# A change to a kernel

A Trainium2 kernel in Tile for eight cores. Each change is traced through the code before it is run; then its result is given, and at the end why.

## The inputs

From the reference program:

~~~python
D_MODEL = 1024
BATCH = 1
SEQ = 512
DEPTH = 2
NSA_HEADS = 8
NSA_HEAD_DIM = 64
NSA_KV_HEADS = 2
NSA_GROUP = NSA_HEADS // NSA_KV_HEADS
NSA_WIDTH = NSA_HEADS * NSA_HEAD_DIM
KV_WIDTH = NSA_KV_HEADS * NSA_HEAD_DIM
CMP_LEN = 32
CMP_STRIDE = 16
CMP_HIDDEN = 256
SLC_LEN = 64
SLC_TOPN = 16
WINDOW = 512
Q_BLOCK = 128
RET_HEADS = 4
RET_HEAD_DIM = 128
RET_WIDTH = RET_HEADS * RET_HEAD_DIM
RET_CHUNK = 128
MEM_LEN = 256
MEM_HEADS = 4
MEM_HEAD_DIM = D_MODEL // MEM_HEADS
D_FF = 2816
EPS = 1e-6
NEG = -1e30
IN_SIZES = (NSA_WIDTH,
            KV_WIDTH, KV_WIDTH,
            KV_WIDTH, KV_WIDTH,
            KV_WIDTH, KV_WIDTH,
            NSA_HEADS * 3,
            RET_WIDTH, RET_WIDTH, RET_WIDTH, RET_WIDTH)
IN_WIDTH = sum(IN_SIZES)
IN_OFFSETS = tuple(int(o) for o in np.cumsum(IN_SIZES)[:-1])
kernel_name = "hymba_nsa_retention_macaron"
~~~

The reference program's inputs, by name, type and shape, before any split over the cores:

~~~text
x: bfloat16 [1, 512, 1024]
mem: bfloat16 [1, 256, 1024]
ffn1_pre_g: bfloat16 [2, 1024]
ffn1_w_gate: bfloat16 [2, 1024, 2816]
ffn1_w_up: bfloat16 [2, 1024, 2816]
ffn1_w_down: bfloat16 [2, 2816, 1024]
ffn1_post_g: bfloat16 [2, 1024]
mix_pre_g: bfloat16 [2, 1024]
w_in: bfloat16 [2, 1024, 3352]
cmp_pe: bfloat16 [2, 2, 32, 64]
cmp_w1: bfloat16 [2, 2, 2048, 256]
cmp_w2: bfloat16 [2, 2, 256, 64]
nsa_out_g: bfloat16 [2, 512]
ret_gn_g: bfloat16 [2, 512]
w_out: bfloat16 [2, 1024, 1024]
mix_post_g: bfloat16 [2, 1024]
xa_pre_g: bfloat16 [2, 1024]
xa_mem_g: bfloat16 [2, 1024]
xa_wq: bfloat16 [2, 1024, 1024]
xa_wk: bfloat16 [2, 1024, 1024]
xa_wv: bfloat16 [2, 1024, 1024]
xa_wo: bfloat16 [2, 1024, 1024]
xa_post_g: bfloat16 [2, 1024]
ffn2_pre_g: bfloat16 [2, 1024]
ffn2_w_gate: bfloat16 [2, 1024, 2816]
ffn2_w_up: bfloat16 [2, 1024, 2816]
ffn2_w_down: bfloat16 [2, 2816, 1024]
ffn2_post_g: bfloat16 [2, 1024]
~~~

## The kernel

This version passes the check below. Parts that the changes do not touch are left out, as marked.

~~~python
import numpy as np
import ml_dtypes
import concourse.bass as bass
from concourse import mybir
BF = mybir.dt.bfloat16
F32 = mybir.dt.float32
HF = mybir.dt.float16
ACT = mybir.ActivationFunctionType
ALU = mybir.AluOpType
AX = mybir.AxisListType
SH = ("core_a", "core_b", "hbm")
GROUPS = [list(range(8))]
D = 1024
FFC = 352
# ... lines 15 to 20 stand in the diff
    spec = {}
    for f in ("ffn1", "ffn2"):
        spec[f + "_w_gate"] = (None, None, SH)
        spec[f + "_w_up"] = (None, None, SH)
        spec[f + "_w_down"] = (None, SH, None)
    spec["xa_wk"] = (None, None, SH)
    spec["xa_wv"] = (None, None, SH)
    return spec
def _constants():
    p = np.arange(128)
    ident = np.eye(128)
    sel = np.zeros((2, 128, 32))
    for i in range(2):
        for q in range(128):
            sel[i, q, i * 16 + q % 16] = 1.0
    tri = np.where(p[None, :] <= p[:, None], 0.0, NEG)
    cm = np.zeros((128, 4, 32))
    for t in range(4):
# ... lines 39 to 67 stand in the diff
        _Kernel(tc, ins, outs, es).run()
class _Kernel:
    def __init__(self, tc, ins, outs, es):
        self.tc, self.nc, self.ins, self.outs = tc, tc.nc, ins, outs
        self.cp = es.enter_context(tc.sbuf_pool(name="const", bufs=1))
        self.wp = es.enter_context(tc.sbuf_pool(name="wts", bufs=1))
        self.ap = es.enter_context(tc.sbuf_pool(name="act", bufs=2))
        self.sp = es.enter_context(tc.sbuf_pool(name="small", bufs=4))
        self.pm = es.enter_context(tc.psum_pool(name="pm", bufs=4))
        self.pa = es.enter_context(tc.psum_pool(name="pa", bufs=4))
        self.uid = 0
    def n(self, s):
        self.uid += 1
        return f"{s}{self.uid}"
    def mmps(self):
        return self.pm.tile([128, 512], F32, name=self.n("mm"), tag="mm")
    def atps(self):
        return self.pa.tile([128, 512], F32, name=self.n("at"), tag="at")
    def allgather(self, dst, src, pat, stream=None):
        with self.tc.collective(replica_groups=GROUPS, shared_outs=[dst], sems=1, stream=stream) as cc:
            (recv,) = cc.sems
            inc = cc.remote_dma_broadcast_einops(dst, src, remote_sem=recv, repeat=pat)
            cc.wait_inc(recv, inc, acquire=[dst])
    def alltoall(self, dst, src, pat, stream=None, sizes=None):
        with self.tc.collective(replica_groups=GROUPS, shared_outs=[dst], sems=1, stream=stream) as cc:
            (recv,) = cc.sems
            inc = cc.remote_dma_broadcast_einops(dst, src, remote_sem=recv, rearrange=pat, sizes=sizes)
# ... lines 95 to 184 stand in the diff
        wd = self.wp.tile([128, 3, D], BF, name=self.n("wd"), tag="wd", bufs=2)
# ... lines 186 to 196 stand in the diff
        wf = self.wp.tile([128, 8, 576], BF, name=self.n("wf"), tag="wf", bufs=1)
        wv = self.wp.tile([128, 8, 259], BF, name=self.n("wv"), tag="wv", bufs=1)
        src = self.ins["w_in"][l].rearrange("(k p) n -> p k n", p=128)
# ... lines 200 to 206 stand in the diff
        ld(wf[:, :, 192:256], g4 * 64 + OFF_KC, 64)
        ld(wf[:, :, 256:320], g4 * 64 + OFF_VC, 64)
        ld(wf[:, :, 320:448], h2 * 128 + OFF_QR, 128)
        ld(wf[:, :, 448:576], h2 * 128 + OFF_KR, 128)
        ld(wv[:, :, 0:64], g4 * 64 + OFF_VS, 64)
        ld(wv[:, :, 64:128], g4 * 64 + OFF_VW, 64)
        ld(wv[:, :, 128:192], pid * 64 + OFF_VR, 64)
        ld(wv[:, :, 192:256], pid * 64 + OFF_GR, 64)
        ld(wv[:, :, 256:259], pid * 3 + OFF_G, 3)
        return wf, wv
    def load_cmp(self, l):
        nc, ins = self.nc, self.ins
        w1, w2 = [], []
        pe = self.wp.tile([128, 2, 16], BF, name=self.n("pe"), tag="pe", bufs=1)
        for kv in range(2):
# ... lines 222 to 234 stand in the diff
        bias = self.wp.tile([128, 4], F32, name=self.n("cbias"), tag="cbias", bufs=1)
        ps = self.atps()
        for kv in range(2):
            for ht in range(2):
                o = kv * 2 + ht
                for j in range(16):
                    nc.tensor.matmul(
                        ps[:, o : o + 1], w1[kv][:, j, ht * 128 : ht * 128 + 128], pe[:, kv, j : j + 1],
                        start=(j == 0), stop=(j == 15))
        nc.vector.tensor_copy(bias[:], ps[:, 0:4])
        return w1, w2, bias
    def load_sq(self, nm, l):
        nc = self.nc
        w = self.wp.tile([128, 8, D], BF, name=self.n(nm), tag=nm, bufs=1)
        if nm == "w_out":
# ... lines 250 to 261 stand in the diff
        v = self.sp.tile([128, w], F32, name=self.n("v"), tag="rs_v")
        nc.vector.tensor_scalar(v[:], ss, inv_n, eps, op0=ALU.mult, op1=ALU.add)
        nc.gpsimd.tensor_tensor(out, v[:], self.mh.to_broadcast([128, w]), op=ALU.pow)
    def rows_rstd(self, src, eps):
        nc = self.nc
        junk = self.ap.tile([128, 256], BF, name=self.n("junk"), tag="junk", bufs=1)
        ss = self.sp.tile([128, 1], F32, name=self.n("ss"), tag="ss")
        nc.scalar.activation(junk[:], src, ACT.Square, accum_out=ss[:])
        ps = self.atps()
        nc.tensor.matmul(ps[:, 0:1], self.m4, ss[:], start=True, stop=True)
        r = self.sp.tile([128, 1], F32, name=self.n("r"), tag="rr")
        self.rsqrt(r[:], ps[:, 0:1], 1.0 / D, eps)
        return r
# ... lines 275 to 281 stand in the diff
        nc = self.nc
        r = self.rows_rstd(self.x[c][:], EPS)
        xb = self.ap.tile([128, 256], HF, name=self.n("xnb"), tag="xnb")
        nc.scalar.activation(xb[:], self.x[c][:], ACT.Copy)
        dg = self.ap.tile([128, 128], HF, name=self.n("dg"), tag="dg")
        nc.vector.tensor_scalar_mul(dg[:], self.ident, r[:])
        ps = self.atps()
        for ft in range(2):
            nc.tensor.matmul(ps[:, ft * 128 : ft * 128 + 128], xb[:, ft * 128 : ft * 128 + 128], dg[:], start=True, stop=True)
        hT = self.ap.tile([128, 8, 32], HF, name=self.n("hT"), tag="hT")
        k = self.gcol[gname, l]
        pv = ps[:, 0:256].rearrange("p (f q t) -> p f q t", f=2, q=4)
        hv = hT[:].rearrange("p (q f) t -> p f q t", f=2)
        gv = self.gT[:, k : k + 8].rearrange("p (q f) -> p f q", f=2)
        for f in range(2):
            nc.vector.tensor_tensor(hv[:, f], pv[:, f], gv[:, f].unsqueeze(2).to_broadcast([128, 4, 32]), op=ALU.mult)
        return hT
    def gather_h(self, c, hT, nat=False):
        hall = self.ap.tile([128, 8, 8, 32], HF, name=self.n("hall"), tag=f"hall{c}", bufs=1)
        self.allgather(hall[:].rearrange("p r k t -> p r (k t)"), hT[:].rearrange("p k t -> p (k t)"), "R p f -> S p R f", stream=c)
        hv = hall[:].rearrange("p r k (i a) -> p k i r a", i=2)
        rhs = lambda kt: hv[:, kt]
        if not nat:
            return rhs, None
        hn = self.ap.tile([128, 8, 2, 128], HF, name=self.n("hnat"), tag="hnat", bufs=1)
        for i in range(2):
            eng = self.nc.vector if i == 0 else self.nc.gpsimd
            eng.tensor_copy(hn[:, :, i, :].rearrange("p k (r a) -> p k r a", a=16), hv[:, :, i])
        return rhs, lambda kt, i: hn[:, kt, i, :]
    def first_h(self, c):
        nc = self.nc
        hall = self.ap.tile([128, 8, 256], HF, name=self.n("hall0"), tag=f"hall{c}", bufs=1)
        k = self.gcol["ffn1_pre_g", 0]
        ss = self.sp.tile([128, 2], F32, name=self.n("ss0"), tag="ss0")
        for i in range(2):
            junk = self.ap.tile([128, D], BF, name=self.n("junk0"), tag="hnat", bufs=1)
            nc.scalar.activation(junk[:], self.xt[c][:, i, :], ACT.Square, accum_out=ss[:, i : i + 1])
        r = self.sp.tile([128, 2], F32, name=self.n("r0"), tag="r0")
        self.rsqrt(r[:], ss[:], 1.0 / D, EPS, w=2)
        for i in range(2):
            dg = self.ap.tile([128, 128], HF, name=self.n("dg"), tag="dg")
            nc.vector.tensor_scalar_mul(dg[:], self.ident, r[:, i : i + 1])
            for kb in range(2):
                ps = self.atps()
                for q in range(4):
                    kt = kb * 4 + q
                    nc.tensor.matmul(ps[:, q * 128 : q * 128 + 128], self.xt[c][:, i, kt * 128 : kt * 128 + 128], dg[:], start=True, stop=True)
                if kb == 0:
                    nc.vector.tensor_tensor(
                        hall[:, 0:4, i * 128 : i * 128 + 128], ps[:].rearrange("p (k t) -> p k t", k=4),
                        self.gT[:, k : k + 4].unsqueeze(2).to_broadcast([128, 4, 128]), op=ALU.mult)
                else:
                    for q in range(4):
                        nc.scalar.activation(hall[:, 4 + q, i * 128 : i * 128 + 128], ps[:, q * 128 : q * 128 + 128], ACT.Copy, scale=self.gT[:, k + 4 + q : k + 5 + q])
        return (lambda kt: hall[:, kt, :]), (lambda kt, i: hall[:, kt, i * 128 : i * 128 + 128])
    def ffn(self, c, h, w):
        nc = self.nc
        rhs, _ = h
        wg, wu, wd = w
# ... lines 341 to 354 left out
        for i in range(2):
            ys = self.ap.tile([128, D], BF, name=self.n("ys"), tag="ys", bufs=2)
# ... lines 357 to 368 left out
        ps = self.atps()
# ... lines 370 to 373 left out
    def mix_in(self, c, h, w):
# ... lines 375 to 397 left out
        gates = []
        osend = self.ap.tile([128, 2, 192], HF, name=self.n("osend"), tag="osend")
# ... lines 400 to 404 left out
            t = self.ap.tile([128, 67], F32, name=self.n("gt"), tag="gt")
# ... lines 406 to 415 left out
    def compress(self, c, w):
        nc = self.nc
        w1, w2, bias = w
        n0, nn = (0, 15) if c == 0 else (15, 16)
        ps = self.atps()
        for kv in range(2):
            src = self.kc2 if kv == 0 else self.vc2
            for ht in range(2):
                o = (kv * 2 + ht) * 16
                for j in range(16):
                    st = 2 * j + 16 * n0
                    nc.tensor.matmul(
                        ps[:, o : o + nn], w1[kv][:, j, ht * 128 : ht * 128 + 128],
                        src[:, st : st + 16 * (nn - 1) + 1 : 16], start=(j == 0), stop=(j == 15))
        pv = ps[:, 0:64].rearrange("p (o n) -> p o n", o=4)[:, :, 0:nn]
        xb = self.sp.tile([128, 4, 16], F32, name=self.n("cxb"), tag="cxb")
        nc.vector.tensor_tensor(xb[:, :, 0:nn], pv, bias[:].unsqueeze(2).to_broadcast([128, 4, nn]), op=ALU.add)
        t = self.sp.tile([128, 4, 16], F32, name=self.n("cxt"), tag="cxt")
        nc.scalar.activation(t[:, :, 0:nn], xb[:, :, 0:nn], ACT.Tanh, scale=0.5)
        nc.vector.scalar_tensor_tensor(self.hid[:, :, n0 : n0 + nn], t[:, :, 0:nn], 1.0, xb[:, :, 0:nn], op0=ALU.add, op1=ALU.mult)
        ps = self.atps()
        for ht in range(2):
            nc.tensor.matmul(ps[0:64, 0:nn], w2[0][:, ht, :], self.hid[:, ht, n0 : n0 + nn], start=(ht == 0), stop=(ht == 1))
        nc.scalar.activation(self.kcaug[0:64, n0 : n0 + nn], ps[0:64, 0:nn], ACT.Copy, scale=0.5)
        na = n0 + nn
        ps = self.atps()
        for ht in range(2):
            nc.tensor.matmul(ps[0:na, 0:64], self.hid[:, 2 + ht, 0:na], w2[1][:, ht, :], start=(ht == 0), stop=(ht == 1))
        vc = self.sp.tile([32, 64], HF, name=self.n("vcmp"), tag="vcmp")
        nc.scalar.activation(vc[0:na, :], ps[0:na, 0:64], ACT.Copy, scale=0.5)
        return vc
    def attend(self, t, i, osend, gate, vc):
# ... lines 448 to 470 left out
        cf = self.sp.tile([128, 3], F32, name=self.n("cf"), tag="cf")
# ... lines 472 to 474 left out
        ps = self.atps()
# ... lines 476 to 479 left out
        PT = []
# ... lines 481 to 484 left out
            pt = self.ap.tile([128, 128 if b == 0 else 512], HF, name=self.n("PT"), tag=f"PT{b}")
# ... lines 486 to 500 left out
        for b in (1, 2):
            for kt in range(t + 1):
                nc.tensor.matmul(po[:, 0:64], PT[b][:, kt * 128 : kt * 128 + 128], self.vv[:, kt, (b - 1) * 64 : b * 64], start=False, stop=(b == 2 and kt == t))
        nc.vector.tensor_copy(osend[:, i, 0:128], po[:, 0:128])
    def mix_out(self, c, l, osend, wout):
        nc = self.nc
        orv = self.ap.tile([128, 2, 192], HF, name=self.n("orv"), tag="orv")
        self.alltoall(orv[:].rearrange("p i f -> p (i f)"), osend[:].rearrange("p i f -> p (i f)"), "R (S a) f -> S (R a) f", stream=c)
        st = self.sp.tile([128, 3, 2], F32, name=self.n("st"), tag="st")
        junk = self.ap.tile([128, 64], BF, name=self.n("junk"), tag="junkm")
        for i in range(2):
            nc.scalar.activation(junk[:], orv[:, i, 0:64], ACT.Square, accum_out=st[:, 0, i : i + 1])
            nc.scalar.activation(junk[:], orv[:, i, 64:128], ACT.Square, accum_out=st[:, 1, i : i + 1])
        nc.vector.tensor_reduce(st[:, 2, :], orv[:, :, 64:128], axis=AX.X, op=ALU.add)
        ps = self.atps()
        nc.tensor.matmul(ps[:, 0:2], self.pav, st[:, 0, :], start=True, stop=True)
        nc.tensor.matmul(ps[:, 2:6], self.p2, st[:, 1:3, :].rearrange("p a b -> p (a b)"), start=True, stop=True)
        v = self.sp.tile([128, 4], F32, name=self.n("mv"), tag="mv")
        nc.vector.tensor_scalar(v[:, 0:2], ps[:, 0:2], 1.0 / 512, EPS, op0=ALU.mult, op1=ALU.add)
# ... lines 520 to 522 left out
        nc.vector.tensor_tensor(m2[:], mu[:], mu[:], op=ALU.mult)
        va = self.sp.tile([128, 2], F32, name=self.n("va"), tag="va")
        nc.vector.scalar_tensor_tensor(va[:], ps[:, 2:4], 1.0 / 128, m2[:], op0=ALU.mult, op1=ALU.subtract)
        nc.vector.tensor_scalar(v[:, 2:4], va[:], 0.0, EPS, op0=ALU.max, op1=ALU.add)
        r = self.sp.tile([128, 4], F32, name=self.n("mr"), tag="mr")
        nc.gpsimd.tensor_tensor(r[:], v[:], self.mh.to_broadcast([128, 4]), op=ALU.pow)
        on = self.ap.tile([128, 2, 128], HF, name=self.n("on"), tag="on")
        for i in range(2):
            nc.vector.tensor_scalar_mul(on[:, i, 0:64], orv[:, i, 0:64], r[:, i : i + 1])
            tt = self.ap.tile([128, 64], F32, name=self.n("ot"), tag="ot")
            nc.vector.tensor_scalar(tt[:], orv[:, i, 64:128], mu[:, i : i + 1], r[:, 2 + i : 3 + i], op0=ALU.subtract, op1=ALU.mult)
            nc.vector.tensor_tensor(on[:, i, 64:128], tt[:], orv[:, i, 128:192], op=ALU.mult)
        ps = self.atps()
        for i in range(2):
            nc.tensor.matmul(ps[:, i * 128 : i * 128 + 128], on[:, i, :], self.ident, start=True, stop=True)
        oT = self.ap.tile([128, 8, 32], HF, name=self.n("oT"), tag="oT")
        k = self.gcol["mixo", l]
        for i in range(2):
            nc.vector.tensor_tensor(
                oT[:, :, i * 16 : i * 16 + 16], ps[:, i * 128 : i * 128 + 128].rearrange("p (r a) -> p r a", a=16),
                self.gT[:, k : k + 8].unsqueeze(2).to_broadcast([128, 8, 16]), op=ALU.mult)
        return self.rowmm(oT, wout)
    def rowmm(self, xT, w):
        ps = self.atps()
        for kt in range(8):
            for dq in range(4):
                self.nc.tensor.matmul(
                    ps[dq * 32 : dq * 32 + 32, 0:256], xT[:, kt, :], w[:, kt, dq * 256 : dq * 256 + 256],
                    start=(kt == 0), stop=(kt == 7), tile_position=(0, dq * 32))
        return ps[:, 0:256]
    def mem_setup(self):
        nc, ins = self.nc, self.ins
        scr = self.wp.tile([128, 8, D], BF, name="memscr", tag="xa_wo", bufs=1)
        mt = scr[:, 0:2, :]
        nc.scalar.dma_start(out=mt, in_=ins["mem"][0].rearrange("(t p) d -> p t d", p=128))
        ss = self.sp.tile([128, 2], F32, name="mss")
        for i in range(2):
            junk = self.ap.tile([128, D], BF, name=self.n("junk0"), tag="hnat", bufs=1)
            nc.scalar.activation(junk[:], mt[:, i, :], ACT.Square, accum_out=ss[:, i : i + 1])
        r = self.sp.tile([128, 2], F32, name="mrs")
        self.rsqrt(r[:], ss[:], 1.0 / D, EPS, w=2)
        mT = scr[:, 2:4, :].bitcast(HF).rearrange("p a (b n) -> p (a b) n", n=256)
        for i in range(2):
            dg = self.ap.tile([128, 128], HF, name=self.n("dg"), tag="dg")
            nc.vector.tensor_scalar_mul(dg[:], self.ident, r[:, i : i + 1])
            for kb in range(2):
                ps = self.atps()
                for q in range(4):
                    kt = kb * 4 + q
                    nc.tensor.matmul(ps[:, q * 128 : q * 128 + 128], mt[:, i, kt * 128 : kt * 128 + 128], dg[:], start=True, stop=True)
                nc.scalar.activation(mT[:, kb * 4 : kb * 4 + 4, i * 128 : i * 128 + 128], ps[:].rearrange("p (k t) -> p k t", k=4), ACT.Copy)
        self.kv = []
        for l in range(2):
            k = self.gcol["xa_mem_g", l]
            wk = scr[:, 4:6, :].rearrange("p a (b n) -> p (a b) n", n=256)
            nc.scalar.dma_start(out=wk[:, :, 0:128], in_=ins["xa_wk"][l].rearrange("(k p) n -> p k n", p=128))
            nc.scalar.dma_start(out=wk[:, :, 128:256], in_=ins["xa_wv"][l].rearrange("(k p) n -> p k n", p=128))
            wg = scr[:, 6:8, :].bitcast(HF).rearrange("p a (b n) -> p (a b) n", n=256)
            nc.gpsimd.tensor_tensor(wg, wk, self.gT[:, k : k + 8].unsqueeze(2).to_broadcast([128, 8, 256]), op=ALU.mult)
            kvs = self.wp.tile([128, 512], HF, name=self.n("kvs"), tag="kvs", bufs=1)
            ps = self.mmps()
            for kt in range(8):
                nc.tensor.matmul(ps[:, 0:256], wg[:, kt, 0:128], mT[:, kt, :], start=(kt == 0), stop=(kt == 7))
            nc.vector.tensor_copy(kvs[:, 0:256], ps[:, 0:256])
            ps = self.mmps()
            for m in range(2):
                for kt in range(8):
                    nc.tensor.matmul(ps[:, m * 128 : m * 128 + 128], mT[:, kt, m * 128 : m * 128 + 128], wg[:, kt, 128:256], start=(kt == 0), stop=(kt == 7))
            nc.vector.tensor_copy(kvs[:, 256:512], ps[:, 0:256])
            kva = self.wp.tile([128, 8, 512], HF, name=self.n("kva"))
            self.allgather(kva[:], kvs[:], "R p f -> S p R f", stream="kv")
            self.kv.append(kva)
    def xattn(self, c, l, hT, wq, wo):
        nc = self.nc
        kva = self.kv[l]
        qp = self.rowmm(hT, wq)
        qb = self.ap.tile([128, 256], HF, name=self.n("qb"), tag="x256", bufs=4)
        nc.scalar.activation(qb[:], qp, ACT.Copy)
        ps = self.atps()
        for hf in range(2):
            nc.tensor.matmul(ps[:, hf * 128 : hf * 128 + 128], qb[:, hf * 128 : hf * 128 + 128], self.ident, start=True, stop=True)
        qT = self.ap.tile([128, 256], HF, name=self.n("qT"), tag="x256", bufs=4)
        nc.vector.tensor_copy(qT[:], ps[:, 0:256])
        ps = self.atps()
        for hf in range(2):
            for h in range(4):
                nc.tensor.matmul(
                    ps[h * 32 : h * 32 + 32, 0:256], qT[:, hf * 128 + h * 32 : hf * 128 + h * 32 + 32], kva[:, h * 2 + hf, 0:256],
                    start=(hf == 0), stop=(hf == 1), tile_position=(0, h * 32))
        nm = self.sp.tile([128, 1], F32, name=self.n("xm"), tag="xm")
        nc.vector.tensor_reduce(nm[:], ps[:, 0:256], axis=AX.X, op=ALU.max, negate=True)
        nc.vector.tensor_scalar_mul(nm[:], nm[:], 1.0 / 16)
        p = self.ap.tile([128, 256], HF, name=self.n("xp"), tag="x256", bufs=4)
        sm = self.sp.tile([128, 1], F32, name=self.n("xs"), tag="xs")
        nc.scalar.activation(p[:], ps[:, 0:256], ACT.Exp, bias=nm[:], scale=1.0 / 16, accum_out=sm[:])
        rs = self.sp.tile([128, 1], F32, name=self.n("xr"), tag="xr")
        nc.vector.reciprocal(rs[:], sm[:])
        dg = self.ap.tile([128, 128], HF, name=self.n("dg"), tag="dg")
        nc.vector.tensor_scalar_mul(dg[:], self.ident, rs[:])
        ps = self.atps()
        for m in range(2):
            nc.tensor.matmul(ps[:, m * 128 : m * 128 + 128], p[:, m * 128 : m * 128 + 128], dg[:], start=True, stop=True)
        pT = self.ap.tile([128, 256], HF, name=self.n("xpT"), tag="x256", bufs=4)
        nc.vector.tensor_copy(pT[:], ps[:, 0:256])
        ps = self.atps()
# ... lines 628 to 631 left out
        oT = self.ap.tile([128, 8, 32], HF, name=self.n("xoT"), tag="xoT")
        nc.vector.tensor_copy(oT[:].rearrange("p k t -> p (k t)"), ps[:, 0:256])
        return self.rowmm(oT, wo)
    def store(self, c):
        nc = self.nc
        xb = self.ap.tile([128, 256], BF, name=self.n("xo"), tag="xo")
        nc.vector.tensor_copy(xb[:], self.x[c][:])
        xa = self.ap.tile([128, 8, 256], BF, name=self.n("xa"), tag=f"hall{c}", bufs=1)
        self.allgather(xa[:], xb[:], "R p f -> S p R f", stream=c)
        ov = self.outs[0][0][c * 256 : c * 256 + 256, :].rearrange("(i r a) d -> i a r d", i=2, r=8)
        for dq in range(4):
            for i in range(2):
# ... lines 644 to 707 stand in the diff
~~~

## The check

Each version is built for the chip and then run in the instruction-level simulator with its race detector on. The run must end, and the outputs must be finite and agree with the reference within bounds. A version can fail by a data race, a semaphore race, a deadlock, NaN or inf, wrong values, a read of memory that it has not written, or a refusal by the build. The simulator fills memory that was never written with NaN and refuses most reads of bytes that still belong to an earlier tile. Tile gives a tile its slot at its first write; tiles of one tag take their slots in the order in which the code first writes them, while other ready work may be reordered; a deadlock over slots is found when the kernel is built.

## Change 1, to the kernel above

~~~diff
--- before.py
+++ after.py
@@ -15,6 +15,7 @@
 NEG = -1e30
 EPS = 1e-6
 NBLOCKS = 8
+LIM = 4
 OFF_Q, OFF_KC, OFF_VC, OFF_KS, OFF_VS, OFF_KW, OFF_VW = 0, 512, 640, 768, 896, 1024, 1152
 OFF_G, OFF_QR, OFF_KR, OFF_VR, OFF_GR = 1280, 1304, 1816, 2328, 2840
 def input_shard_spec():
@@ -39,29 +40,34 @@
         tok = t * 128 + p[:, None]
         n = np.arange(32)[None, :]
         cm[:, t, :] = np.where(16 * n + 31 <= tok, 0.0, NEG)
-    cb = np.concatenate([ident, 0.5 * ident, sel[0], sel[1], tri, cm.reshape(128, 128)], axis=1)
     m4 = (p[:, None] % 32 == p[None, :] % 32).astype(np.float32)
     pa = (p[:, None] % 16 == p[None, :] % 16).astype(np.float32)
     p2 = pa * (p[:, None] // 32 == p[None, :] // 32)
     valid = (p >= 31).astype(np.float32)[:, None]
     mh = np.full((128, 1), -0.5, np.float32)
-    cf = np.concatenate([m4, pa, p2, valid, mh], axis=1).astype(np.float32)
+    bc = np.zeros((128, 128))
+    for q in range(4):
+        bc[q, q * 32 : q * 32 + 32] = 1.0
+    cb = np.concatenate([ident, 0.5 * ident, sel[0], sel[1], tri, cm.reshape(128, 128), bc, m4, pa, p2, valid, mh], axis=1)
     t = np.arange(512)
     n = np.arange(32)
-    al = np.zeros((8, 2, 544))
+    al = np.zeros((8, 2, 1056))
     for h in range(8):
         s = 2.0 ** (-(h + 1))
-        al[h, 0, :512] = s * 128 * (t // 128)
-        al[h, 1, :512] = s * (t % 128)
-        al[h, 0, 512:] = s * 16 * n
-    dec = np.zeros((4, 128, 4, 128))
-    for h in range(4):
-        lg = np.log(1.0 - 2.0 ** (-5.0 - h))
+        for o in (0, 512):
+            al[h, 0, o : o + 512] = s * 128 * (t // 128)
+            al[h, 1, o : o + 512] = s * (t % 128)
+        al[h, 0, 1024:] = s * 16 * n
+    dec = np.zeros((8, 128, 576))
+    for c in range(8):
+        lg = np.log(1.0 - 2.0 ** (-5.0 - c // 2))
         for j in range(4):
             dl = 128 * (3 - j) + p[None, :] - p[:, None]
-            dec[h, :, j, :] = np.where(dl >= 0, np.exp(np.maximum(dl, 0) * lg), 0.0) * 128 ** -0.5
-    b = ml_dtypes.bfloat16
-    return cb.astype(b), cf, al.astype(np.float16), dec.reshape(4, 128, 512).astype(np.float16)
+            dec[c, :, j * 128 : j * 128 + 128] = np.where(dl >= 0, np.exp(np.maximum(dl, 0) * lg), 0.0) * 128 ** -0.5
+        for i in range(2):
+            for a in range(16):
+                dec[c, c * 16 + a, 512 + i * 32 + i * 16 + a] = 1.0
+    return cb.astype(ml_dtypes.bfloat16), al.astype(np.float16), dec.astype(np.float16)
 def kernel(tc, ins, outs):
     from contextlib import ExitStack
     with ExitStack() as es:
@@ -95,90 +101,100 @@
             cc.wait_inc(recv, inc, acquire=[dst])
     def setup(self):
         nc, ins, cp = self.nc, self.ins, self.cp
-        cb_np, cf_np, al_np, dec_np = _constants()
+        cb_np, al_np, dec_np = _constants()
         cbd = nc.inline_tensor(cb_np, name="kc_b")
-        cfd = nc.inline_tensor(cf_np, name="kc_f")
         ald = nc.inline_tensor(al_np, name="kc_al")
         decd = nc.inline_tensor(dec_np, name="kc_dec")
+        self.loads = []
         xts = self.wp.tile([128, 8, D], BF, name="xts", tag="w_out", bufs=1)
         self.xt = [xts[:, 2 * c : 2 * c + 2, :] for c in range(2)]
         xv = ins["x"][0].rearrange("(t p) d -> p t d", p=128)
-        for c in range(2):
-            nc.sync.dma_start(out=self.xt[c], in_=xv[:, 2 * c : 2 * c + 2, :])
-        cb = cp.tile([128, 576], BF, name="cb")
+        gr = cp.tile([128, 128], BF, name="grows")
+        nc.vector.memset(gr[:], 0.0)
+        for i in range(2):
+            nc.sync.dma_start(out=self.xt[0][:, i : i + 1, :], in_=xv[:, i : i + 1, :])
+        NB = 1090
+        cb = cp.tile([128, NB], BF, name="cb")
         nc.scalar.dma_start(out=cb[:], in_=cbd[:, :])
-        cf = cp.tile([128, 386], F32, name="cf")
-        nc.scalar.dma_start(out=cf[:], in_=cfd[:, :])
+        self.gcol = {}
+        r = 0
+        names = ("ffn1_pre_g", "mix_pre_g", "xa_pre_g", "ffn2_pre_g", "xa_mem_g")
+        for nm in names:
+            eng = nc.scalar if r == 0 else nc.gpsimd
+            eng.dma_start(out=gr[r : r + 16, :], in_=ins[nm].rearrange("l (k p) -> (l k) p", p=128))
+            for l in range(2):
+                self.gcol[nm, l] = r + 8 * l
+            r += 16
+        nc.gpsimd.dma_start(out=gr[r : r + 16, 0:64], in_=ins["nsa_out_g"].rearrange("l (k p) -> (l k) p", p=64))
+        nc.gpsimd.dma_start(out=gr[r : r + 16, 64:128], in_=ins["ret_gn_g"].rearrange("l (k p) -> (l k) p", p=64))
+        for l in range(2):
+            self.gcol["mixo", l] = r + 8 * l
+        self.pid = nc.sync.partition_id()
         self.ident = cb[:, 0:128]
         self.identh = cb[:, 128:256]
         self.sel = [cb[:, 256:288], cb[:, 288:320]]
         self.tri = cb[:, 320:448]
         self.cm = cb[:, 448:576].rearrange("p (t n) -> p t n", t=4)
+        self.bc4 = cb[0:4, 576:704]
+        cf = cp.tile([128, 386], F32, name="cf")
+        nc.gpsimd.tensor_copy(cf[:], cb[:, 704:1090])
         self.m4, self.pav, self.p2 = cf[:, 0:128], cf[:, 128:256], cf[:, 256:384]
         self.valid, self.mh = cf[:, 384:385], cf[:, 385:386]
-        gr = cp.tile([128, 128], BF, name="grows")
-        nc.vector.memset(gr[:], 0.0)
-        self.gcol = {}
-        r = 0
-        for l in range(2):
-            for nm in ("ffn1_pre_g", "mix_pre_g", "xa_pre_g", "ffn2_pre_g", "xa_mem_g"):
-                nc.scalar.dma_start(out=gr[r : r + 8, :], in_=ins[nm][l].rearrange("(k p) -> k p", p=128))
-                self.gcol[nm, l] = r
-                r += 8
-            nc.scalar.dma_start(out=gr[r : r + 8, 0:64], in_=ins["nsa_out_g"][l].rearrange("(k p) -> k p", p=64))
-            nc.scalar.dma_start(out=gr[r : r + 8, 64:128], in_=ins["ret_gn_g"][l].rearrange("(k p) -> k p", p=64))
-            self.gcol["mixo", l] = r
-            r += 8
+        fw = self.load_ffn("ffn1", 0, x1=lambda: nc.sync.dma_start(out=self.xt[1], in_=xv[:, 2:4, :]))
+        self.dec = cp.tile([128, 576], HF, name="dec")
+        nc.sync.dma_start(out=self.dec[:], in_=decd[bass.ds(self.pid, 1), :, :][0])
+        kaug = cp.tile([66, 1056], HF, name="kaug")
+        nc.sync.dma_start(out=kaug[64:66, :], in_=ald[bass.ds(self.pid, 1), :, :][0])
+        self.ksaug, self.kwaug, self.kcaug = kaug[:, 0:512], kaug[:, 512:1024], kaug[:, 1024:1056]
+        self.gT = cp.tile([128, 128], F32, name="gT")
         gps = self.atps()
-        nc.tensor.matmul(gps[:, 0:128], gr[:], self.ident, start=True, stop=True)
-        self.gT = cp.tile([128, 128], F32, name="gT")
-        nc.vector.tensor_copy(self.gT[:], gps[:, 0:128])
-        for l in range(2):
-            k = self.gcol["mixo", l]
-            nc.vector.tensor_scalar_mul(self.gT[64:128, k : k + 8], self.gT[64:128, k : k + 8], 0.5)
-        self.pid = nc.sync.partition_id()
-        self.x = []
-        for c in range(2):
-            xb = cp.tile([128, 256], BF, name=f"xb{c}")
-            for dq in range(4):
-                for i in range(2):
-                    nc.sync.dma_start(
-                        out=xb[dq * 32 + i * 16 : dq * 32 + i * 16 + 16, :],
-                        in_=ins["x"][0][bass.ds(self.pid * 16 + (c * 256 + i * 128), 16), dq * 256 : dq * 256 + 256],
-                    )
-            x = cp.tile([128, 256], F32, name=f"x{c}")
-            nc.vector.tensor_copy(x[:], xb[:])
-            self.x.append(x)
-        self.gpost = {}
-        for l in range(2):
-            for nm, coef in (("ffn1_post_g", 0.5), ("mix_post_g", 1.0), ("xa_post_g", 1.0), ("ffn2_post_g", 0.5)):
-                g = cp.tile([128, 256], BF, name=f"g_{nm}{l}")
-                for dq in range(4):
-                    nc.scalar.dma_start(
-                        out=g[dq * 32 : dq * 32 + 32, :],
-                        in_=ins[nm][l : l + 1, dq * 256 : dq * 256 + 256].to_broadcast([32, 256]),
-                    )
-                if coef != 1.0:
-                    nc.vector.tensor_scalar_mul(g[:], g[:], coef)
-                self.gpost[nm, l] = g
-        self.ksaug = cp.tile([66, 512], HF, name="ksaug")
-        self.kwaug = cp.tile([66, 512], HF, name="kwaug")
-        self.kcaug = cp.tile([66, 32], HF, name="kcaug")
+        nc.tensor.matmul(gps[:, 0:16], gr[0:16, :], self.ident[0:16, 0:16], start=True, stop=True)
+        nc.vector.tensor_copy(self.gT[:, 0:16], gps[:, 0:16])
+        self.gr = gr
+        self.x = [cp.tile([128, 256], F32, name=f"x{c}") for c in range(2)]
         self.qaug = cp.tile([66, 512], HF, name="qaug")
-        nc.vector.memset(self.qaug[64:66, :], 1.0)
-        av = ald[bass.ds(self.pid, 1), :, :]
-        nc.sync.dma_start(out=self.ksaug[64:66, :], in_=av[0, :, 0:512])
-        nc.sync.dma_start(out=self.kwaug[64:66, :], in_=av[0, :, 0:512])
-        nc.sync.dma_start(out=self.kcaug[64:66, :], in_=av[0, :, 512:544])
-        self.dec = cp.tile([128, 512], HF, name="dec")
-        nc.sync.dma_start(out=self.dec[:], in_=decd[bass.ds(self.pid // 2, 1), :, :][0])
+        nc.gpsimd.memset(self.qaug[64:66, :], 1.0)
         self.kc2 = cp.tile([128, 513], HF, name="kc2")
         self.vc2 = cp.tile([128, 513], HF, name="vc2")
         self.krT = cp.tile([128, 512], HF, name="krT")
         self.qrT = cp.tile([128, 512], HF, name="qrT")
         self.vv = cp.tile([128, 4, 192], HF, name="vv")
         self.hid = cp.tile([128, 4, 32], HF, name="hid")
-    def load_ffn(self, f, l):
+        return fw
+    def setup2(self):
+        nc, ins, cp = self.nc, self.ins, self.cp
+        gps = self.atps()
+        nc.tensor.matmul(gps[:, 0:128], self.gr[:], self.ident, start=True, stop=True)
+        nc.vector.tensor_copy(self.gT[:, 16:96], gps[:, 16:96])
+        for l in range(2):
+            k = self.gcol["mixo", l]
+            nc.vector.tensor_scalar_mul(self.gT[64:128, k : k + 8], self.gT[64:128, k : k + 8], 0.5)
+        gpo = cp.tile([128, 4, 512], BF, name="gpost")
+        self.gpost = {}
+        for j, (nm, coef) in enumerate((("ffn1_post_g", 0.5), ("mix_post_g", 1.0), ("xa_post_g", 1.0), ("ffn2_post_g", 0.5))):
+            gp = self.ap.tile([128, 512], BF, name=self.n("gprow"), tag=f"PT{1 + j % 2}")
+            nc.gpsimd.dma_start(out=gp[0:4, :].rearrange("q (l f) -> q l f", l=2), in_=ins[nm].rearrange("l (q f) -> q l f", q=4))
+            ps = self.atps()
+            nc.tensor.matmul(ps[:], self.bc4, gp[0:4, :], start=True, stop=True)
+            nc.scalar.activation(gpo[:, j, :], ps[:], ACT.Copy, scale=coef)
+            for l in range(2):
+                self.gpost[nm, l] = gpo[:, j, l * 256 : l * 256 + 256]
+        for c in range(2):
+            ps = self.atps()
+            for i in range(2):
+                for dq in range(4):
+                    nc.tensor.matmul(
+                        ps[dq * 32 : dq * 32 + 32, 0:256], self.dec[:, 512 + i * 32 : 544 + i * 32], self.xt[c][:, i, dq * 256 : dq * 256 + 256],
+                        start=(i == 0), stop=(i == 1), tile_position=(0, dq * 32))
+            nc.vector.tensor_copy(self.x[c][:], ps[:, 0:256])
+    def load(self, dst, src):
+        ins = self.nc.sync.dma_start(out=dst, in_=src)
+        if len(self.loads) >= LIM:
+            self.tc.add_manual_dep(
+                ins.ins, self.loads[-LIM].ins.name,
+                mybir.DependencyInfo(mybir.DependencyClass.Sync, mybir.DependencyReason.DATA), reason="load throttle")
+        self.loads.append(ins)
+    def load_ffn(self, f, l, x1=None):
         nc, ins = self.nc, self.ins
         wg = self.wp.tile([128, 8, FFC], BF, name=self.n("wg"), tag="wg", bufs=2)
         wu = self.wp.tile([128, 8, FFC], BF, name=self.n("wu"), tag="wu", bufs=2)
@@ -186,11 +202,14 @@
         gv = ins[f + "_w_gate"][l].rearrange("(k p) n -> p k n", p=128)
         uv = ins[f + "_w_up"][l].rearrange("(k p) n -> p k n", p=128)
         for h in range(4):
-            nc.sync.dma_start(out=wg[:, 2 * h : 2 * h + 2, :], in_=gv[:, 2 * h : 2 * h + 2, :])
-            nc.sync.dma_start(out=wu[:, 2 * h : 2 * h + 2, :], in_=uv[:, 2 * h : 2 * h + 2, :])
+            self.load(wg[:, 2 * h : 2 * h + 2, :], gv[:, 2 * h : 2 * h + 2, :])
+        for h in range(4):
+            self.load(wu[:, 2 * h : 2 * h + 2, :], uv[:, 2 * h : 2 * h + 2, :])
+        if x1 is not None:
+            x1()
         for k in range(3):
             w = min(128, FFC - k * 128)
-            nc.sync.dma_start(out=wd[:w, k, :], in_=ins[f + "_w_down"][l, k * 128 : k * 128 + w, :])
+            self.load(wd[:w, k, :], ins[f + "_w_down"][l, k * 128 : k * 128 + w, :])
         return wg, wu, wd
     def load_in(self, l):
         nc, pid = self.nc, self.pid
@@ -200,7 +219,7 @@
         g4 = pid // 4
         h2 = pid // 2
         def ld(dst, off, w):
-            nc.sync.dma_start(out=dst, in_=src[:, :, bass.ds(off, w)])
+            self.load(dst, src[:, :, bass.ds(off, w)])
         ld(wf[:, :, 0:64], pid * 64 + OFF_Q, 64)
         ld(wf[:, :, 64:128], g4 * 64 + OFF_KS, 64)
         ld(wf[:, :, 128:192], g4 * 64 + OFF_KW, 64)
@@ -222,13 +241,13 @@
             a = self.wp.tile([128, 16, 256], BF, name=self.n("w1"), tag=f"w1_{kv}", bufs=1)
             v = ins["cmp_w1"][l, kv].rearrange("(j p) n -> p j n", p=128)
             for q in range(4):
-                nc.sync.dma_start(out=a[:, 4 * q : 4 * q + 4, :], in_=v[:, 4 * q : 4 * q + 4, :])
+                self.load(a[:, 4 * q : 4 * q + 4, :], v[:, 4 * q : 4 * q + 4, :])
             b = self.wp.tile([128, 2, 64], BF, name=self.n("w2"), tag=f"w2_{kv}", bufs=1)
-            nc.sync.dma_start(out=b[:], in_=ins["cmp_w2"][l, kv].rearrange("(j p) n -> p j n", p=128))
+            self.load(b[:], ins["cmp_w2"][l, kv].rearrange("(j p) n -> p j n", p=128))
             w1.append(a)
             w2.append(b)
         per = self.wp.tile([32, 128], BF, name=self.n("per"), tag="per", bufs=1)
-        nc.sync.dma_start(out=per[:], in_=ins["cmp_pe"][l].rearrange("k (j u) d -> (k j) (u d)", u=2))
+        self.load(per[:], ins["cmp_pe"][l].rearrange("k (j u) d -> (k j) (u d)", u=2))
         ps = self.atps()
         nc.tensor.matmul(ps[:, 0:32], per[:], self.ident[0:32, 0:32], start=True, stop=True)
         nc.vector.tensor_copy(pe[:].rearrange("p a b -> p (a b)"), ps[:, 0:32])
@@ -250,12 +269,12 @@
             a = self.ins[nm][l, 0:512, :].rearrange("(k p) n -> p k n", p=64)
             b = self.ins[nm][l, 512:1024, :].rearrange("(k p) n -> p k n", p=64)
             for q in range(4):
-                nc.sync.dma_start(out=w[0:64, 2 * q : 2 * q + 2, :], in_=a[:, 2 * q : 2 * q + 2, :])
-                nc.sync.dma_start(out=w[64:128, 2 * q : 2 * q + 2, :], in_=b[:, 2 * q : 2 * q + 2, :])
+                self.load(w[0:64, 2 * q : 2 * q + 2, :], a[:, 2 * q : 2 * q + 2, :])
+                self.load(w[64:128, 2 * q : 2 * q + 2, :], b[:, 2 * q : 2 * q + 2, :])
         else:
             v = self.ins[nm][l].rearrange("(k p) n -> p k n", p=128)
             for q in range(8):
-                nc.sync.dma_start(out=w[:, q, :], in_=v[:, q, :])
+                self.load(w[:, q, :], v[:, q, :])
         return w
     def rsqrt(self, out, ss, inv_n, eps, w=1):
         nc = self.nc
@@ -275,7 +294,7 @@
     def post_norm(self, c, y, gname, l, eps):
         nc = self.nc
         yg = self.ap.tile([128, 256], F32, name=self.n("yg"), tag="f256", bufs=4)
-        nc.vector.tensor_tensor(yg[:], y, self.gpost[gname, l][:], op=ALU.mult)
+        nc.vector.tensor_tensor(yg[:], y, self.gpost[gname, l], op=ALU.mult)
         r = self.rows_rstd(y, eps)
         nc.vector.scalar_tensor_tensor(self.x[c][:], yg[:], r[:], self.x[c][:], op0=ALU.mult, op1=ALU.add)
     def pre_norm(self, c, gname, l):
@@ -644,64 +663,117 @@
                 eng = nc.sync if i == 0 else nc.scalar
                 eng.dma_start(out=ov[i][:, :, dq * 256 : dq * 256 + 256], in_=xa[dq * 32 + i * 16 : dq * 32 + i * 16 + 16, :, :])
     def run(self):
-        C = range(2)
-        self.setup()
-        fw = self.load_ffn("ffn1", 0)
-        h = [self.first_h(c) for c in C]
-        blk = 0
-        for l in range(2):
-            if blk >= NBLOCKS:
-                break
-            ys = [None, None]
-            if l == 0:
-                ys = [self.ffn(c, h[c], fw) for c in C]
-                wi = self.load_in(l)
-                wc = self.load_cmp(l)
-                self.mem_setup()
+        A, B = 0, 1
+        h, y, os_, gt, vc = {}, {}, {}, {}, {}
+        W = {}
+        nb = NBLOCKS
+        def F1(c, l):
+            y[c] = self.ffn(c, h[c], W["f1", l])
+        def P1(c, l):
+            self.post_norm(c, y[c], "ffn1_post_g", l, 4 * EPS)
+            if 4 * l + 1 < nb:
+                h[c] = self.gather_h(c, self.pre_norm(c, "mix_pre_g", l), nat=True)
+        def I(c, l):
+            os_[c], gt[c] = self.mix_in(c, h[c], W["in", l])
+        def a(c, l):
+            vc[c] = self.compress(c, W["cmp", l])
+            for i in range(2):
+                self.attend(2 * c + i, i, os_[c], gt[c][i], vc[c])
+        def M(c, l):
+            y[c] = self.mix_out(c, l, os_[c], W["w_out", l])
+            self.post_norm(c, y[c], "mix_post_g", l, EPS)
+        def X(c, l):
+            hT = self.pre_norm(c, "xa_pre_g", l)
+            yy = self.xattn(c, l, hT, W["xa_wq", l], W["xa_wo", l])
+            self.post_norm(c, yy, "xa_post_g", l, EPS)
+            if 4 * l + 3 < nb:
+                h[c] = self.gather_h(c, self.pre_norm(c, "ffn2_pre_g", l))
+        def F2(c, l):
+            y[c] = self.ffn(c, h[c], W["f2", l])
+        def P2(c, l):
+            self.post_norm(c, y[c], "ffn2_post_g", l, 4 * EPS)
+            if 4 * l + 4 < nb:
+                h[c] = self.gather_h(c, self.pre_norm(c, "ffn1_pre_g", l + 1))
+        def LD(what, l):
+            if what in ("f1", "f2"):
+                W[what, l] = self.load_ffn("ffn" + what[1], l)
+            elif what == "in":
+                W[what, l] = self.load_in(l)
+            elif what == "cmp":
+                W[what, l] = self.load_cmp(l)
             else:
-                ys = [self.ffn(c, h[c], fw) for c in C]
-                wi = self.load_in(l)
-                wc = self.load_cmp(l)
-            blk += 1
-            for c in C:
-                self.post_norm(c, ys[c], "ffn1_post_g", l, 4 * EPS)
-                if blk < NBLOCKS:
-                    h[c] = self.gather_h(c, self.pre_norm(c, "mix_pre_g", l), nat=True)
-            if blk >= NBLOCKS:
-                break
-            wout = self.load_sq("w_out", l)
-            wq = self.load_sq("xa_wq", l)
-            wo = self.load_sq("xa_wo", l)
-            fw = self.load_ffn("ffn2", l)
-            os_ = []
-            for c in C:
-                osend, gates = self.mix_in(c, h[c], wi)
-                vc = self.compress(c, wc)
-                for i in range(2):
-                    self.attend(2 * c + i, i, osend, gates[i], vc)
-                os_.append(osend)
-            blk += 1
-            for c in C:
-                y = self.mix_out(c, l, os_[c], wout)
-                self.post_norm(c, y, "mix_post_g", l, EPS)
-            if blk >= NBLOCKS:
-                break
-            blk += 1
-            for c in C:
-                hT = self.pre_norm(c, "xa_pre_g", l)
-                y = self.xattn(c, l, hT, wq, wo)
-                self.post_norm(c, y, "xa_post_g", l, EPS)
-                if blk < NBLOCKS:
-                    h[c] = self.gather_h(c, self.pre_norm(c, "ffn2_pre_g", l))
-            if blk >= NBLOCKS:
-                break
-            blk += 1
-            ys = [self.ffn(c, h[c], fw) for c in C]
-            if blk < NBLOCKS:
-                fw = self.load_ffn("ffn1", l + 1)
-            for c in C:
-                self.post_norm(c, ys[c], "ffn2_post_g", l, 4 * EPS)
-                if blk < NBLOCKS:
-                    h[c] = self.gather_h(c, self.pre_norm(c, "ffn1_pre_g", l + 1))
-        for c in C:
-            self.store(c)
+                W[what, l] = self.load_sq(what, l)
+        W["f1", 0] = self.setup()
+        h[A] = self.first_h(A)
+        F1(A, 0)
+        h[B] = self.first_h(B)
+        self.setup2()
+        LD("in", 0)
+        P1(A, 0)
+        F1(B, 0)
+        if nb > 1:
+            LD("cmp", 0)
+            LD("w_out", 0)
+            self.mem_setup()
+            I(A, 0)
+            a(A, 0)
+        P1(B, 0)
+        if nb > 1:
+            LD("xa_wq", 0)
+            LD("xa_wo", 0)
+            LD("f2", 0)
+            M(A, 0)
+            I(B, 0)
+            if nb > 2:
+                X(A, 0)
+            a(B, 0)
+            M(B, 0)
+        if nb > 3:
+            LD("f1", 1)
+            F2(A, 0)
+        if nb > 2:
+            X(B, 0)
+        if nb > 3:
+            P2(A, 0)
+        if nb > 4:
+            F1(A, 1)
+        if nb > 3:
+            F2(B, 0)
+            if nb > 4:
+                LD("in", 1)
+                P1(A, 1)
+                LD("cmp", 1)
+            if nb > 5:
+                I(A, 1)
+            P2(B, 0)
+        if nb > 5:
+            LD("w_out", 1)
+            a(A, 1)
+        if nb > 4:
+            F1(B, 1)
+        if nb > 5:
+            LD("xa_wq", 1)
+            LD("xa_wo", 1)
+            LD("f2", 1)
+            M(A, 1)
+        if nb > 4:
+            P1(B, 1)
+        if nb > 5:
+            I(B, 1)
+            if nb > 6:
+                X(A, 1)
+            a(B, 1)
+            M(B, 1)
+        if nb > 7:
+            F2(A, 1)
+        if nb > 6:
+            X(B, 1)
+        if nb > 7:
+            P2(A, 1)
+            self.store(A)
+            F2(B, 1)
+            P2(B, 1)
+            self.store(B)
+        else:
+            self.store(A)
+            self.store(B)
~~~

### Trace

1. Inventory, in diff order.
 - Constants: `LIM = 4`. `cb` grows to carry `bc`, `m4`, `pa`, `p2`, `valid`, `mh`; `al` is [8,2,1056]; `dec` is [8,128,576] with selector columns.
 - `setup`: fewer DMAs, `gr` rows regrouped, one `kaug` tile, `gT` filled in two parts, and `fw` loaded inside it.
 - `setup2`: the rest of `gT`, `gpost` by matmul (tags `PT1`/`PT2`, `at`), `self.x` by selector matmul.
 - `load`: a manual dependency on the fourth earlier load, used by all weight loads. `load_ffn` splits its wg and wu loops.
 - `post_norm`: `gpost` is now an AP.
 - `run`: the two token halves A and B are interleaved. This changes first-write order in tags `hnat`, `hall0/1`, `mm`, `at`, `w_out`, `xa_wo`.

2. Widths of the packed constants: 128+128+32+32+128+128 = 576. `bc` makes 704, and 128·3+2 = 386 makes 1090 = `NB`. The slices `cb[0:4, 576:704]` and `cb[:, 704:1090]` match, and `cf` stays F32 with 386 columns. The values 0, 1 and -0.5 are exact in bf16. GpSimd reads and writes SBUF only here. Closed.

3. Rows of `gr`: r = 0, 16, 32, 48, 64 for the five gains, then 80 for `mixo`; `gcol` = r + 8l, so the last row is 95. `rearrange("l (k p) -> (l k) p")` puts layer l at 8l. Does `first_h` read gains before `setup2`? It reads `gT[:, 0:8]`, which `nc.vector.tensor_copy(self.gT[:, 0:16], gps[:, 0:16])` writes. Every other column is written by `self.gT[:, 16:96]` in `setup2`, traced before `mem_setup` (columns 64 to 79) and `pre_norm`. Rows 96 to 127 of `gr` come from the memset. Closed.

4. `kaug`: 512+512+32 = 1056 columns, equal to `al`. `kcaug` is `1024:1056`, where `al[h, 0, 1024:]` holds the block term. `dec[c]` uses `c // 2` for the retention head, as `pid // 2` did, and is now indexed by pid. Closed.

5. `self.x` in `setup2`: for c, i, dq the stationary operand is `dec[:, 512+32i : 544+32i]`, [128, 32], with a one at row pid·16+a, column i·16+a. The output is partition dq·32 + i·16 + a, the layout that the removed DMAs wrote. The two passes over i accumulate in quadrant dq with `start=(i == 0)`. The i=0 pass covers all four dq before i=1, but each dq is its own quadrant, and the Trainium skill on PSUM says a first matmul clears only the bank in the quadrants it writes. The other quadrants keep their bits. All share one row tile. Closed.

6. `gpost`: `bc4` [4,128] against `gp[0:4, :]` [4,512] broadcasts row q to partitions 32q to 32q+31 in one bank. The tile `gprow` is 1024 bytes, as `PT1` is. Its last read is that matmul, before any `attend`. Closed.

7. `load`: from the fifth load on, load n waits for load n−4. Could that oppose slot order? Each load waits only on an earlier one in the code. A load may also wait for a slot: `w_out` 0 replaces `xts`, last read in `setup2`; `xa_wo` 0 replaces `memscr`, last read in `mem_setup`; `in` 1 follows `I(B, 0)`. All those readers precede the loads in the code, so the throttle adds no backward edge of its own.

8. PSUM held across phases: if the omitted tail of `ffn` returns its `ps`, `y[A]` holds one `at` slot from `F1(A, 0)` to `P1(A, 0)`, with three left for `first_h(B)` and `setup2`. Later `y[A]` from `F1(A, 1)` and `y[B]` from `F2(B, 0)` overlap, leaving two. No stretch is seen that needs more at once.

9. Tag `hnat`, `self.ap`, `bufs=1`. The first writes in the new order are:
 - `first_h(A)` and `first_h(B)`: `junk0`, two each.
 - `P1(A, 0)`: `gather_h(..., nat=True)` allocates `hn` and writes it with `eng.tensor_copy(hn[:, :, i, :]...)`.
 - `mem_setup()`: two more `junk0` tiles, `tag="hnat", bufs=1`, written by `nc.scalar.activation(junk[:], mt[:, i, :], ACT.Square, accum_out=...)`.
 - `P1(B, 0)`: the next `hn`.
 The question is who reads A's `hn`, and when. The lambda `lambda kt, i: hn[:, kt, i, :]` is part of `h[A]`, whose consumer is `I(A, 0)`, that is `self.mix_in(c, h[c], W["in", l])`. In `run` that call stands after `self.mem_setup()`. In the old order `mem_setup` came before any `gather_h(..., nat=True)`, so its junk only followed the junk of `first_h`.

10. The single `hnat` slot therefore has to go from A's `hn` to `mem_setup`'s junk, and it is released only after all accessors of `hn`, including those in `I(A, 0)`. Can the scheduler simply run `I(A, 0)` first, since other ready work may be reordered? Its reads of `hn` feed a projection, and the reading lines are left out. A per-kt [128 features, 128 tokens] operand is a matmul operand, and matmul output goes to PSUM. The kernel has two PSUM pools, reached through `mmps()` (tag `mm`) and `atps()` (tag `at`).

11. Does `mem_setup` stand ahead of `I(A, 0)` in both tags?
 - Its `at` tiles: `ps = self.atps()`, written by matmuls of `mt` with `dg`. `dg` needs `r`, which needs `rsqrt(r[:], ss[:])`, and `ss` is the `accum_out` of the two junk activations.
 - Its `mm` tiles: `ps = self.mmps()`, written from `mT`, which is copied from those `at` tiles.
 Tiles of one tag are first written in code order. So no `mm` or `at` tile of `I(A, 0)` is written before these, however many of the four slots are free.

12. The cycle is: `mem_setup` junk waits for `hnat`; `hnat` waits for the matmuls of `I(A, 0)` that read `hn`; those wait for their PSUM tile's turn in `mm` or `at`; that turn waits for `mem_setup`'s PSUM tiles; those wait for `ss`, and so for the junk. Moving work on ScalarE or TensorE does not break it, since each edge is a slot or a data edge.

13. Is the same seen elsewhere? `P1(B, 0)` follows `I(A, 0)` and `a(A, 0)`; `P1(A, 1)` follows `I(B, 0)`; `P1(B, 1)` follows `I(A, 1)`. Each new `hn` comes after the previous one's reader in code, so those hand-overs are in order. Only the `mem_setup` junk falls between an `hn` and its reader. The `hall{c}` tags are replaced after their readers too: for A, `F1(A, 0)` precedes the gather of `P1(A, 0)`, and `I(A, 0)` precedes that of `X(A, 0)`.

14. Weighing: layouts, gains, constants and selectors close by their indices. The `hnat` cycle at `mem_setup` holds on every schedule, given that `mix_in` reads the natural copy built for it into one of the two PSUM tags; that reading line is unseen and is the only reservation. The forecast is a slot deadlock found when the kernel is built, before any value is computed.

Verdict before the run: it deadlocks (chance of passing: 6 in 100).

### Result

The version deadlocked.

~~~text
concourse.bass_interp.DeadlockException: Deadlock detected!
Tile junk0107_667 (needed by I-668, InstActivation from kernel.py::580) is waiting for a slot of tag 'hnat' of pool 'act' (bufs=1); all of that tag's slots are held by hnat77_456.
Tile xa_wo202_1099 (needed by I-1100, InstDMACopy from kernel.py::191) is waiting for a slot of tag 'xa_wo' of pool 'wts' (bufs=1); all of that tag's slots are held by memscr_664.
If the tiles on a line above must be live at the same time, raise bufs= for their tag or give some of them another tag.
Core 0, ins I-670, InstActivation from kernel.py::580 deadlocked waiting for instruction I-668, InstActivation from kernel.py::580 to start in instruction I-670
Core 0, ins I-673, InstTensorScalarPtr from kernel.py::282 deadlocked waiting for instruction I-670, InstActivation from kernel.py::580 to complete in instruction I-673
Core 0, ins I-673, InstTensorScalarPtr from kernel.py::282 deadlocked waiting for instruction I-668, InstActivation from kernel.py::580 to complete in instruction I-673
Core 0, ins I-674, InstTensorTensor from kernel.py::283 deadlocked waiting for instruction I-673, InstTensorScalarPtr from kernel.py::282 to complete in instruction I-674
Core 0, ins I-676, InstTensorScalarPtr from kernel.py::586 deadlocked waiting for instruction I-674, InstTensorTensor from kernel.py::283 to complete in instruction I-676
Core 0, ins I-678, InstMatmult from kernel.py::591 deadlocked waiting for instruction I-676, InstTensorScalarPtr from kernel.py::586 to complete in instruction I-678
Core 0, ins I-679, InstMatmult from kernel.py::591 deadlocked waiting for instruction I-676, InstTensorScalarPtr from kernel.py::586 to complete in instruction I-679
Core 0, ins I-679, InstMatmult from kernel.py::591 deadlocked waiting for instruction I-678, InstMatmult from kernel.py::591 to start in instruction I-679
Core 0, ins I-680, InstMatmult from kernel.py::591 deadl
~~~

## Trying a fix

Steps 9 to 12 found this: `junk0107_667`, needed by I-668 at line 580, is `mem_setup`'s junk, and `hnat77_456` is A's `hn`. `xa_wo202_1099` only queues behind `memscr_664`. The message is cut at I-680. The junk needs bytes outside `hnat`; `scr` has dead ones.

~~~diff
--- before.py
+++ after.py
@@ -577,6 +577,5 @@
         ss = self.sp.tile([128, 2], F32, name="mss")
         for i in range(2):
-            junk = self.ap.tile([128, D], BF, name=self.n("junk0"), tag="hnat", bufs=1)
-            nc.scalar.activation(junk[:], mt[:, i, :], ACT.Square, accum_out=ss[:, i : i + 1])
+            nc.scalar.activation(scr[:, 6 + i, :], mt[:, i, :], ACT.Square, accum_out=ss[:, i : i + 1])
         r = self.sp.tile([128, 2], F32, name="mrs")
         self.rsqrt(r[:], ss[:], 1.0 / D, EPS, w=2)
~~~

Planes 6 and 7 of `scr` hold nothing until `wg` is written, later in code and in data order, so the squares wait for no `hn`. Each is D wide in BF, as the junk was, and no space is added. The new overwrite by `wg` is an ordinary dependency inside one tile. What remains is a second fault that the deadlock hid, in PSUM slots held by `y` or in left-out lines. Chance of passing: 80 in 100.

The patched version passed the check.

The pass confirms that no slot deadlock remains and that the check finds no second fault; the patched version was not run on a chip. It cures the fault and keeps the new phase order. "later in code and in data order" is half false: `wg` reads `wk` and `gT`, not the squares, so only its overwrite of their bytes orders it. That is what is given up: the first `wg` write waits for both squares. `first_h`'s junk precedes any `hn` and needs no mending.

## Why change 1 failed

The deciding rule is the check's: a tile takes its slot at its first write, and tiles of one tag are first written in code order. A scratch tile in a one-slot tag therefore waits for the last reader of the tile before it. Before the change, `mem_setup()` ran ahead of the first `gather_h(..., nat=True)`, so the same junk line met no live `hn`. The return edge through PSUM is likely, since `mix_in`'s reading lines are left out.

On a chip. The build stops while the instructions are being ordered, so no program exists and nothing reaches a chip.

The trace in hindsight. The forecast was right. Step 9 decided it by setting the `hnat` first writes in the new order against the place of `I(A, 0)`; steps 11 and 12 closed the cycle. The message confirms the slot wait and the chain from the junk to the matmuls; the return edge through PSUM order is not in the printed part. Step 1 is false in two details that do not touch the verdict. `mem_setup` loads `xa_wk` and `xa_wv` by `nc.scalar.dma_start`, so not all weight loads go through `load`. Of the tags it lists, only `hnat`, `mm` and `at` change their first-write order; `hall0`, `hall1`, `w_out` and `xa_wo` each keep theirs. Step 3 says that `self.gT[:, 16:96]` covers every other column of `gT`; columns 96 to 127 are not written, and no printed gain column reaches them. Step 10 rested on the left-out lines of `mix_in`, and step 8 on the left-out tail of `ffn`. The reservation of step 14, that `mix_in` reads `hn` into one of the two PSUM tags, fits the result but is not printed. The pass of the patched version shows, for the simulator, that the parts closed in steps 2 to 8 and 13 hide no second fault that the check catches.

To carry over. When a change reorders phases, list the first writes of every tag in the new code order, scratch tiles included; with `bufs=1` each new tile needs the slot of the one before it. Check that no use of the earlier tile that must free the slot waits, through data or through the slots of another tag, for the new tile. A use that only stands later in the code, and waits for nothing that depends on the new tile, closes no cycle.
